# A change to a kernel

A Trainium2 kernel in raw Bass. Each change is traced through the code before it is run; then its result is given, and at the end why.

## The inputs

From the reference program:

~~~python
D_MODEL = 1024
BATCH = 1
SEQ = 1024
DEPTH = 1
HEAD_DIM = 64
FOX_HEADS = 8
DIL_GROUPS = ((128, 1), (512, 4), (2048, 16))
DIL_HEADS_PER_GROUP = 4
DIL_HEADS = DIL_HEADS_PER_GROUP * len(DIL_GROUPS)
D_FF = 4 * D_MODEL
ROPE_THETA = 500000.0
ROPE_DIM = HEAD_DIM // 4
Q_BLOCK = 128
EPS = 1e-6
NEG_INF = -1e30
FOX_W = FOX_HEADS * HEAD_DIM
DIL_W = DIL_HEADS * HEAD_DIM
DIL_OUT_W = DIL_HEADS_PER_GROUP * HEAD_DIM
IN_SPLIT_SIZES = (FOX_W, FOX_W, FOX_W, FOX_HEADS, DIL_W, DIL_W, DIL_W, D_MODEL, D_MODEL)
D_IN = sum(IN_SPLIT_SIZES)
kernel_name = 'hybrid_fox_dilated_gated_block'
_drawn_inputs = setup_inputs
def setup_inputs(seed: int = 0) -> dict:
    key = jax.random.key(seed)
    ks = jax.random.split(key, 12)
    f32 = jnp.float32
    def nrm(k, shape, fan_in):
        return jax.random.normal(k, shape, f32) * (fan_in ** -0.5)
    return {
        'x': jax.random.normal(ks[0], (BATCH, SEQ, D_MODEL), f32),
        'norm_attn_g': 1.0 + 0.02 * jax.random.normal(ks[1], (DEPTH, D_MODEL), f32),
        'w_in': nrm(ks[2], (DEPTH, D_MODEL, D_IN), D_MODEL),
        'b_forget': 2.0 + 0.5 * jax.random.normal(ks[3], (DEPTH, FOX_HEADS), f32),
        'w_branch_a': nrm(ks[4], (DEPTH, FOX_W, D_MODEL), FOX_W),
        'w_branch_b': nrm(ks[5], (DEPTH, DIL_OUT_W, D_MODEL), DIL_OUT_W),
        'w_out': nrm(ks[6], (DEPTH, D_MODEL, D_MODEL), D_MODEL),
        'norm_mlp_g': 1.0 + 0.02 * jax.random.normal(ks[7], (DEPTH, D_MODEL), f32),
        'w_up': nrm(ks[8], (DEPTH, D_MODEL, D_FF), D_MODEL),
        'w_down': nrm(ks[9], (DEPTH, D_FF, D_MODEL), D_FF),
        'norm_final_g': 1.0 + 0.02 * jax.random.normal(ks[10], (D_MODEL,), f32),
    }
def setup_inputs(seed=0):
    import zlib
    import numpy as np
    out = dict(_drawn_inputs(seed))
    spreads = {}
    factors = {'norm_attn_g': 6.822, 'norm_mlp_g': 8.932, 'norm_final_g': 8.483}
    for name, (base, spread) in spreads.items():
        noise = np.random.default_rng([zlib.crc32(name.encode()), seed]).standard_normal(out[name].shape)
        drawn = base * np.exp(spread * noise) if base else spread * noise
        out[name] = __import__('jax').numpy.asarray(drawn.astype(out[name].dtype))
    for name, factor in factors.items():
        out[name] = (out[name] * factor).astype(out[name].dtype)
    return out
~~~

## The kernel

This version passes the check below. Parts that the changes do not touch are left out, as marked.

~~~python
from contextlib import ExitStack
import concourse.bass as bass
from concourse import mybir
ALU = mybir.AluOpType
ACT = mybir.ActivationFunctionType
BF16 = mybir.dt.bfloat16
F32 = mybir.dt.float32
F32R = mybir.dt.float32r
AX_X = mybir.AxisListType.X
P = 128
D = 1024
S = 1024
KC = D // P
# ... lines 14 to 19 left out
DILATIONS = (1, 4, 16)
# ... lines 21 to 28 left out
FF_BLOCKS = 8
N_DIL = 2 * len(DILATIONS)
N_FOX = FOX_HEADS // 2
N_GATE = KC
CH0 = 1
CH_OUT = CH0 + 3 * (N_DIL + N_FOX + N_GATE)
PRIME = 1
STEPS = 16
MIX = N_DIL + N_FOX
def group_steps(t):
    if t == N_DIL:
# ... lines 40 to 47 left out
def dil_of(t):
    return DILATIONS[t // 2] if t < N_DIL else None
def column(G):
    t, s = divmod(G, STEPS)
    if t >= N_DIL:
# ... lines 53 to 63 left out
def tiles_of(G):
    return key_tiles(G // STEPS, G % STEPS // 2)
# ... lines 66 to 89 left out
def build(nc, x, g_attn, w_in, b_forget, w_branch, w_out, g_mlp, w_up, w_down, g_final, rope, out):
# ... lines 91 to 96 left out
    out_t = out.rearrange("(t p) d -> p t d", p=P)
    with ExitStack() as ctx:
        def sb(name, shape, dt):
            return ctx.enter_context(nc.sbuf_tensor(name, shape, dt))
        def sem(name):
            return ctx.enter_context(nc.semaphore(name))
# ... lines 103 to 105 left out
        raw = sb("raw", [P, 2, 1024], F32)
        wsp = sb("wsp", [P, 2, 2, 1024], F32R)
        tmp = sb("tmp", [P, 7, 1024], F32)
# ... lines 109 to 118 left out
        negmax = sb("negmax", [P, STEPS * MIX], F32)
        rowsum = sb("rowsum", [P, STEPS * MIX], F32)
        rowinv = sb("rowinv", [P, STEPS * MIX], F32)
        xstat = sb("xstat", [P, KC], F32)
        xrstd = sb("xrstd", [P, KC], F32)
# ... lines 124 to 127 left out
        PS = [ctx.enter_context(nc.psum_tensor(f"ps{i}", [P, 1024], F32)) for i in range(4)]
# ... lines 129 to 131 left out
        q_st = work[:, 6144:6912].rearrange("p (b s c) -> p b s c", b=3, s=2)
        pt = work[:, 8 * 1024:12 * 1024].rearrange("p (b s c) -> p b s c", b=2, s=2)
        alpha_nat = work[:, 11264:11456].rearrange("p (g i s h) -> p g i s h", g=3, i=8, s=2)
        alpha_st = work[0:8, 8192:8192 + 3072].rearrange("p (g c) -> p g c", g=3)
        k_raw, v_raw = tmp[:, 4, :], tmp[:, 5, :]
        rope_c, rope_s = tmp[:, 0, :], tmp[:, 1, :]
        psc = [PS[0], PS[1]]
        def psp(u, g):
            return (PS[0] if u <= N_DIL and g % 2 else PS[3])[:, HALF:2 * HALF]
        pso = PS[3][:, 0:HALF]
        lse_nat = tmp[:, 6, 0:96].rearrange("p (g c) -> p g c", g=3)
        top = tmp[:, 6, 96:128]
        lrow = [tmp[0:4, 0, :], tmp[0:4, 1, :], tmp[0:4, 3, :]]
        def q_raw(t):
            return tmp[:, 2 + t % 2, :]
        def probs(G):
            if G < STEPS * N_DIL:
                return tmp[:, 6, (G % 2) * 256:(G % 2 + 1) * 256]
            return tmp[:, G % 2, :]
        br_in = work[:, :].rearrange("p (s k c) -> p s k c", s=2, k=6)
        h_low = work[:, 0:8192].rearrange("p (s k c) -> p s k c", s=2, k=4)
        hid = hspl[:, :, 0:4, :]
        def mlp_in(part, k):
            return h_low[:, part, k, :] if k < 4 else hspl[:, part, k, :]
        og = keep[:, 0:6144].rearrange("p (g c) -> p g c", g=3)
        ob = keep[:, 6144:8192]
        kp = keep[:, :].rearrange("p (k c) -> p k c", k=KC)
        gate0 = (tmp[:, 4, :], tmp[:, 2, :])
        def x_tile(i):
            return keep[:, i * 1024:(i + 1) * 1024]
        forget = [x_tile(i)[0:FOX_HEADS] for i in range(4, 8)]
        def raw_at(n):
            return (raw[:, 1, :], raw[:, 0, :], tmp[:, 2, :], tmp[:, 4, :])[n % 4]
        def wsp_at(n, part):
            return (wsp[:, 1, part, :], wsp[:, 0, part, :], work[:, 8192 + part * 1024:9216 + part * 1024],
                    work[:, 10240 + part * 1024:11264 + part * 1024])[n % 4]
        def loaded_at(n):
            return ((w_in_s[1], 28 + n // 4), (w_in_s[0], 29 + n // 4), (w_in_s[2], 1 + n // 4),
                    (w_in_s[3], 1 + n // 4))[n % 4]
        def to_natural(g, copy, eng):
            eng.wait_ge(lt_done, g + 1)
            dst, src, dil = lrow[g], PS[g][0:4, :], DILATIONS[g]
            if dil > 1:
                dst = dst.rearrange("p (l r) -> p r l", r=dil)
                src = src.rearrange("p (r l) -> p r l", r=dil)
            copy(dst, src).then_inc(lt_out[g], 1)
        x_in = [sem(f"x_in{i}") for i in range(8)]
        small_in = sem("small_in")
        rope_in = sem("rope_in")
        xcol_in = [sem(f"xcol_in{i}") for i in range(2)]
        gfin_in = sem("gfin_in")
        w_in_s = [sem(f"w_loaded{i}") for i in range(4)]
        w_hi = sem("w_hi")
        w_lo = sem("w_lo")
# ... lines 186 to 234 left out
        at_done = sem("at_done")
        alpha_row = [sem(f"alpha_row{g}") for g in range(3)]
        spr_done = sem("spr_done")
        spr_out = sem("spr_out")
        comb_ok = sem("comb_ok")
# ... lines 240 to 243 left out
        mixed_ok = sem("mixed_ok")
        m_hi = sem("m_hi")
        m_lo = sem("m_lo")
        xct_done = sem("xct_done")
        xres = sem("xres")
        resid = sem("resid")
        sq_ok = sem("sq_ok")
        acc_ok = sem("acc_ok")
        mean_done = sem("mean_done")
        mean_out = sem("mean_out")
        rstd_ok = sem("rstd_ok")
        h_hi = sem("h_hi")
        h_lo = sem("h_lo")
        u_r = sem("u_r")
        u_sq = sem("u_sq")
        u_hi = sem("u_hi")
        u_lo = sem("u_lo")
        dn_even = sem("dn_even")
        dn_add = sem("dn_add")
        fsq = sem("fsq")
        facc = sem("facc")
        fmean = sem("fmean")
        fmean_out = sem("fmean_out")
        froot = sem("froot")
        frstd = sem("frstd")
        ft_done = sem("ft_done")
        y_ok = sem("y_ok")
        y_out = [sem(f"y_out{i}") for i in range(2)]
        block = ctx.enter_context(nc.Block())
        @block.sync
        def _(sp):
            def load_chunk(slot, src, dst=None):
                dst = raw[:, slot, :] if dst is None else dst
                n = src.shape[1] * src.shape[2]
                sp.dma_start(dst[:, 0:n].rearrange("p (k c) -> p k c", k=src.shape[1]), src).then_inc(w_in_s[slot], 16)
            for i in range(4):
                sp.dma_start(x_tile(i), x_t[:, i, :]).then_inc(x_in[i], 16)
            sp.dma_start(ga_g[:], g_attn).then_inc(small_in, 16)
            sp.dma_start(gm_g[:], g_mlp).then_inc(small_in, 16)
            sp.dma_start(bfor[0:FOX_HEADS, :], b_forget).then_inc(small_in, 16)
            load_chunk(0, w_in_v[:, :, COL_FA:COL_FA + P])
            for i in range(4, 8):
                sp.dma_start(x_tile(i), x_t[:, i, :]).then_inc(x_in[i], 16)
            load_chunk(1, w_in_v[:, :, COL_KB:COL_KB + P])
            sp.dma_start(tmp[:, 0:2, :], rope).then_inc(rope_in, 16)
            for c in range(2, CH_OUT):
                t, j = divmod(c - CH0, 3)
                t, j = {2: (MIX + 1, 0), 3: (MIX, 2), 4: (MIX + 1, 1)}.get(c - CH0 - 3 * MIX, (t, j))
                m = (t if t < N_DIL else t - N_DIL if t < MIX else t - MIX) * P
                cols = ((COL_KB, COL_QB, COL_VB) if t < N_DIL else (FOX_W, 0, 2 * FOX_W) if t < MIX
                        else (COL_GA, COL_GB, 0))
                src = w_br_v[:, :, m:m + P] if t >= MIX and j == 2 else w_in_v[:, :, cols[j] + m:cols[j] + m + P]
                sp.wait_ge(w_lo, c - 1)
                load_chunk(c % 2, src)
            def xcol(m):
                sp.dma_start(tmp[:, 5 + m % 2, :].rearrange("p (t c) -> p t c", t=8),
                             x_t[:, :, m * P:m * P + P]).then_inc(xcol_in[m % 2], 16)
            SLOT = (1, 0, 2, 3)
            sp.wait_ge(vt_done, 2 * MIX)
            sp.wait_ge(exp_done, STEPS * MIX)
            xcol(0)
            xcol(1)
            for n in range(4):
                sp.wait_ge(w_lo, CH_OUT - 1 + min(n, 1))
                load_chunk(SLOT[n], w_out_v[:, :, n * P:(n + 1) * P], raw_at(n))
            for n in range(KC):
                if n + 2 < KC:
                    sp.wait_ge(xct_done, n + 1)
                    xcol(n + 2)
                if n + 4 < KC:
                    sp.wait_ge(w_lo, CH_OUT + n + 1)
                    load_chunk(SLOT[n % 4], w_out_v[:, :, (n + 4) * P:(n + 5) * P], raw_at(n + 4))
            with sp.Fori(0, FF_BLOCKS) as b:
                for c in range(8):
                    sp.wait_ge(w_lo, b * 8 + (CH_OUT + KC + c - 4 + 1))
                    if c < 4:
                        src = w_up_v[:, :, bass.ds(b * 512 + c * P, P)]
                    else:
                        src = w_dn_v[:, bass.ds(b * 4, 4), (c - 4) * 256:(c - 3) * 256]
                    load_chunk(SLOT[c % 4], src, raw_at(c))
            sp.wait_ge(w_lo, CH_OUT + KC + 8 * FF_BLOCKS)
            sp.dma_start(tmp[:, 2, :], g_final).then_inc(gfin_in, 16)
            for i in range(8):
                sp.wait_ge(y_ok, i + 1)
                sp.dma_start(out_t[:, i, :], tmp[:, i % 2, :]).then_inc(y_out[i % 2], 16)
            for i in range(2):
                sp.wait_ge(y_out[i], 16 * 4)
        @block.gpsimd
        def _(pool):
            n = [0]
            def step(ins):
                n[0] += 1
                ins.then_inc(consts, 1)
            def settle():
                pool.wait_ge(consts, n[0])
            step(pool.memset(ident[:], 0.0))
            step(pool.memset(ident_b[:], 0.0))
            step(pool.memset(masks[:], 0.0))
            step(pool.memset(mean_w[:], 1.0 / D))
            step(pool.memset(eps_c[:], EPS))
            step(pool.memset(fbias[:], 0.0))
            step(pool.memset(fsel[:], 0.0))
            step(pool.memset(spread_f[:], 0.0))
            settle()
            for m in (ident, ident_b):
                step(pool.affine_select(out=m[:], in_=m[:], compare_op=ALU.not_equal, fill=1.0, base=0,
                                        pattern=[[-1, P]], channel_multiplier=1))
            step(pool.affine_select(out=masks[:, 0, :], in_=masks[:, 0, :], compare_op=ALU.is_ge, fill=NEG,
                                    base=0, pattern=[[-1, P]], channel_multiplier=1))
            step(pool.affine_select(out=masks[:, 1, :], in_=masks[:, 1, :], compare_op=ALU.is_ge, fill=NEG,
                                    base=0, pattern=[[1, P]], channel_multiplier=-1))
            step(pool.affine_select(out=masks[:, 2, :], in_=masks[:, 2, :], compare_op=ALU.is_ge, fill=NEG,
                                    base=0, pattern=[[-1, P]], channel_multiplier=1))
            settle()
# ... lines 358 to 370 left out
        def _(pe):
# ... lines 372 to 394 left out
            for half in range(2):
# ... lines 396 to 406 left out
                if half == 0:
                    pe.wait_ge(w_lo, 1)
# ... lines 409 to 413 left out
            ins.then_inc(w_used, 1)
            def project(u, g, a, b):
                c = CH0 + 3 * u + g // 2
                cols = slice((g % 2) * HALF, (g % 2 + 1) * HALF)
                if a == 0:
                    after(pe, raw_out, 6 * u + g - (1 if u <= N_DIL and g else 0))
                    pe.wait_ge(w_lo, c + 1)
                for n in range(a, b):
                    k, (wp, mp) = n // 3, ((0, 0), (0, 1), (1, 0))[n % 3]
                    ins = pe.matmul(psp(u, g), wsp[:, c % 2, wp, k * P:(k + 1) * P], hspl[:, mp, k, cols],
                                    start=(n == 0), stop=(n == 23), skip_group_check=True)
                if b == 24:
                    ins.then_inc(w_used if g % 2 else half_done, 1)
            def project_part(G, part):
                t, s = divmod(G, STEPS)
                if t < MIX:
                    for g, steps in enumerate(group_steps(t)):
                        if s in steps:
                            per = 24 // len(steps)
                            a = (s - steps[0]) * per
                            project(t + 1, g, a + per * part // 3, a + per * (part + 1) // 3)
            def scores(G):
                t, s = divmod(G, STEPS)
                h = s % 2
# ... lines 438 to 443 stand in the diff
                base = tiles[0][0]
                end = tiles[-1][0] + 1 - base
                for c0 in range(0, end, 4):
                    n = min(4, end - c0)
                    o = ps[:, c0 * P:(c0 + n) * P]
                    kc = slice((base + c0) * P, (base + c0 + n) * P)
                    ops = [(q_st[:, G % 3, 0, :], k_st[t % 2][h][:, kc], o),
                           (q_st[:, G % 3, 1, :], k_st[t % 2][h][:, kc], o)]
                    if t >= N_DIL:
                        ops.append((fsel[:, 2 * (t - N_DIL) + h, :], fbias[:, kc], o))
                    for j, mask in tiles:
                        if mask and c0 <= j - base < c0 + n:
                            a = (j - base) * P
                            ops.append((ident_b[:], MASK[mask], ps[:, a:a + P]))
                    for m, (lt, rh, oo) in enumerate(ops):
                        ins = pe.matmul(oo, lt, rh, start=(m == 0), stop=(m == len(ops) - 1), skip_group_check=True)
                ins.then_inc(qk_done, 1)
            def transposes(G):
                pe.wait_ge(exp_done, G + 1)
                if G % STEPS == 1:
                    pe.wait_ge(v_lo, 2 * (G // STEPS) + 2)
                for n, (a, b) in enumerate(units_of(G)):
                    u = units_before(G) + n
                    after(pe, pt_lo, u - 1)
# ... lines 468 to 474 left out
            def values(G):
                t, s = divmod(G, STEPS)
# ... lines 477 to 488 left out
            def value_transposes(t):
                pe.wait_ge(raw_out, 6 * t + 6)
                pe.wait_ge(pt_lo, units_before(STEPS * t + 1))
# ... lines 492 to 495 left out
            def mixer_steps(first, last):
                for G in range(first, last + 4):
# ... lines 498 to 511 left out
                    if G % STEPS == 1 and G < last:
                        value_transposes(G // STEPS)
            for g in range(6):
                project(0, g, 0, 24)
            pe.wait_ge(fz_ok, 1)
            mixer_steps(0, STEPS * N_DIL)
            project(N_DIL + 1, 0, 0, 8)
            pe.wait_ge(lse_ok, 1)
            pe.wait_ge(exp_done, STEPS * N_DIL)
            pe.wait_ge(pt_lo, STEPS * N_DIL)
            lse_v = rowsum[:, 0:96].rearrange("p (g i c) -> p g i c", g=3, i=8)
            for g in range(3):
                for i in range(8):
                    ins = pe.transpose(PS[g][0:4, i * P:(i + 1) * P], lse_v[:, g, i, :], ident[:])
                ins.then_inc(lt_done, 1)
            project(N_DIL + 1, 0, 8, 16)
            pe.wait_ge(ote_done, 8 * N_DIL)
            for g in range(3):
                pe.wait_ge(lt_out[g], 1)
                for i in range(8):
                    ins = pe.transpose(pso[:, g * 32 + i * 4:g * 32 + i * 4 + 4], lrow[g][:, i * P:(i + 1) * P],
                                       ident[0:4, 0:4])
            ins.then_inc(ln_done, 1)
            project(N_DIL + 1, 0, 16, 24)
            pe.wait_ge(alpha_lo, 1)
            for g in range(3):
                for i in range(8):
                    ins = pe.transpose(PS[g][0:8, i * P:(i + 1) * P],
                                       alpha_nat[:, g, i, :, :].rearrange("p s h -> p (s h)").bitcast(F32), ident[:])
# ... lines 541 to 549 stand in the diff
                for half in range(2):
# ... lines 551 to 557 stand in the diff
            pe.wait_ge(pt_lo, units_before(STEPS * MIX))
            pe.wait_ge(ote_done, 8 * MIX)
            def branches(c):
                split_products(PS[2], w_of(c), lambda part, k: br_in[:, part, k, :], 4)
                split_products(PS[3], lambda part, k: wsp[:, c % 2, part, (4 + k) * P:(5 + k) * P],
                               lambda part, k: br_in[:, part, 4 + k, :], 2).then_inc(w_used, 1)
            C = CH0 + 3 * MIX
            pe.wait_ge(w_lo, C + 3)
            split_products(PS[0], w_of(C + 2), h_at, KC).then_inc(w_used, 1)
            pe.wait_ge(w_lo, C + 4)
            pe.wait_ge(br_lo, 6)
            pe.wait_ge(raw_out, 6 * MIX + 4)
            branches(C + 3)
            pe.wait_ge(w_lo, C + 5)
            split_products(PS[1], w_of(C + 4), h_at, KC).then_inc(w_used, 1)
            pe.wait_ge(w_lo, C + 6)
            pe.wait_ge(gmul, 2 + PRIME)
            branches(C + 5)
            with pe.Fori(1, N_GATE // 2) as it:
                for n in range(6):
                    m, j = divmod(n, 3)
                    c = CH0 + 3 * MIX + n
                    if j < 2:
                        pe.wait_ge(sig_ok, it * 4 + 2 * m + PRIME)
                        pe.wait_ge(w_lo, it * 6 + (c + 1))
                        split_products(PS[j], w_of(c), h_at, KC).then_inc(w_used, 1)
                    else:
                        pe.wait_ge(gmul, it * 4 + 2 * m + PRIME)
                        pe.wait_ge(w_lo, it * 6 + (c + 1))
# ... lines 587 to 589 left out
            def x_chunk(n):
# ... lines 591 to 595 left out
                for t in range(8):
                    ins = pe.transpose(PS[2 + n % 2][:, t * P:(t + 1) * P], tmp[:, 5 + n % 2, t * P:(t + 1) * P],
# ... lines 598 to 600 left out
            for n in range(KC):
                if n >= 1:
                    x_chunk(n)
                pe.wait_ge(w_lo, CH_OUT + n + 1)
# ... lines 605 to 611 left out
            def mean_square():
                pe.wait_ge(acc_ok, KC + 1)
                pe.wait_ge(xres, KC)
                for half in range(2):
                    cols = slice(half * HALF, (half + 1) * HALF)
                    ins = pe.matmul(PS[2][:, cols], mean_w[:], tmp[:, 3, cols], start=True, stop=True)
                ins.then_inc(mean_done, 1)
            def mlp_block(b, first):
                for j in range(4):
# ... lines 621 to 627 left out
                    pe.wait_ge(w_lo, b * 8 + (CH_OUT + KC + j + 1))
# ... lines 629 to 635 left out
                for m, hidden in [(0, (0, 1, 2)), (1, (0, 1, 2)), (0, (3,)), (1, (3,))] + [(m, (0, 1, 2, 3))
                                                                                      for m in range(2, 8)]:
                    if hidden[0] == 0:
                        if m % 2 == 0:
                            pe.wait_ge(w_lo, b * 8 + (CH_OUT + KC + 4 + m // 2 + 1))
# ... lines 641 to 657 left out
            with pe.Fori(1, FF_BLOCKS) as b:
                mlp_block(b, False)
            pe.wait_ge(facc, KC)
            for i in range(8):
                ins = pe.matmul(PS[0][:, i:i + 1], tmp[:, 3, i * P:(i + 1) * P], mean_w[:, 0:1], start=True, stop=True)
# ... lines 663 to 670 left out
        def _(act):
# ... lines 672 to 678 left out
            def split_hi(c, wait=0):
                act.wait_ge(w_in_s[c % 2], 16 * (c // 2 + 1))
                after(act, w_used, c - 1)
                act.copy(wsp[:, c % 2, 0, :], raw[:, c % 2, :]).then_inc(w_hi, 1)
# ... lines 683 to 726 left out
            def raw_evacuate(u, g):
# ... lines 728 to 730 left out
                elif g == 2:
                    after(act, q_lo, 2 * STEPS * (u - 1))
                elif g == 4:
                    after(act, vt_done, 2 * u)
                    if u < N_DIL:
# ... lines 736 to 746 left out
            def k_stack(u, h):
                act.wait_ge(raw_out, 6 * u + 2)
                if u < N_DIL:
                    act.wait_ge(roped, 16 * u + 8)
                after(act, qk_done, STEPS * (u - 1))
                row = 64 * h
                act.copy(ordered(k_st[u % 2][h][row:row + 64], u), natural(k_raw[row:row + 64], u)).then_inc(k_hi, 1)
            def q_tile(G):
                t, s = divmod(G, STEPS)
                act.wait_ge(raw_out, 6 * t + 4)
                if t < N_DIL:
# ... lines 758 to 764 left out
            def values_hi(t):
                for bank in range(2):
                    act.wait_ge(vt_done, 2 * t + bank + 1)
                    after(act, pv_done, STEPS * t)
                    act.copy(v_nat[:, 4 * bank:4 * bank + 4, :, 0, :],
                             PS[2][:, bank * HALF:(bank + 1) * HALF].rearrange("p (t h d) -> p t h d", t=4, h=2)
                             ).then_inc(v_hi, 1)
            def exps(G):
                n = len(tiles_of(G))
                c = column(G)
                act.wait_ge(max_done, G + 1)
                after(act, tr_done, units_before(G - 1))
                act.activation(probs(G)[:, 0:n * P], psc[G % 2][:, 0:n * P], ACT.Exp,
                               bias=negmax[:, c:c + 1], accum_out=rowsum[:, c:c + 1]).then_inc(exp_done, 1)
            def probs_hi(G):
                for n, (a, b) in enumerate(units_of(G)):
                    u = units_before(G) + n
                    act.wait_ge(tr_done, u + 1)
                    after(act, pv_done, G - 1)
                    act.copy(pt[:, G % 2, 0, a * P:b * P],
                             PS[2][:, (u % 2) * HALF:(u % 2) * HALF + (b - a) * P]).then_inc(pt_hi, 1)
            def out_part(G):
                c = column(G)
                act.wait_ge(pv_done, G + 1)
                act.wait_ge(inv_done, G + 1)
                after(act, on_done, G - 1)
                act.activation(o_part[:, G % 2, :], pso[:, (G % 2) * P + HD:(G % 2 + 1) * P], ACT.Copy,
# ... lines 792 to 797 stand in the diff
                    dst = tile_tokens(og[:, t // 2, (t % 2) * 1024:(t % 2 + 1) * 1024], t, tile)
                else:
                    dst = keep[:, (t - N_DIL) * 1024 + tile * P:(t - N_DIL) * 1024 + (tile + 1) * P]
                act.copy(dst, tile_view(pso[:, 256:256 + P], t)).then_inc(ote_done, 1)
            def mixer_steps(first, last):
                for G in range(first, last + 4):
                    t, s = divmod(G, STEPS)
                    if group_out(t, s) is not None and G < last:
                        raw_evacuate(t + 1, group_out(t, s))
                    if s == 0 and G > first:
                        raw_evacuate(t, 5 if t < MIX else 3)
                    if G % 2 and G - 5 >= first:
                        out_store((G - 5) // 2)
                    if first <= G - 3 < last:
                        out_part(G - 3)
                    if G < last and G + 2 < STEPS * MIX:
                        q_tile(G + 2)
                    if G < last:
                        exps(G)
                    if first <= G - 1 < last:
                        probs_hi(G - 1)
                    if G < last:
                        if s == 1:
                            values_hi(t)
                        if s == (0 if t == N_DIL else 2):
# ... lines 823 to 831 left out
                                split_hi(CH0 + 3 * t + 6)
            raw_evacuate(0, 0)
            raw_evacuate(0, 1)
            split_hi(3)
            raw_evacuate(0, 2)
            k_stack(0, 0)
            k_stack(0, 1)
            raw_evacuate(0, 3)
            split_hi(4)
            raw_evacuate(0, 4)
            q_tile(0)
            q_tile(1)
            raw_evacuate(0, 5)
            mixer_steps(0, STEPS * N_DIL)
            act.wait_ge(exp_done, STEPS * N_DIL)
            act.wait_ge(inv_done, STEPS * N_DIL)
            act.activation(rowsum[:, 0:96], rowsum[:, 0:96], ACT.Ln).then_inc(ln_ok, 1)
            to_natural(1, lambda dst, src: act.copy(dst, src), act)
            raw_evacuate(N_DIL + 1, 0)
            act.wait_ge(lsub_ok, 1)
            act.activation(lse_nat, lse_nat, ACT.Exp).then_inc(lexp_ok, 1)
            act.wait_ge(alpha_f, 1)
            act.copy(alpha_nat[:, :, :, 0, :], lse_nat.rearrange("p g (i h) -> p g i h", i=8)).then_inc(alpha_hi, 1)
            for g in (1, 2):
# ... lines 856 to 862 stand in the diff
            for k in range(6):
                src = keep[:, k * 1024:(k + 1) * 1024] if k < 4 else ob[:, (k - 4) * 1024:(k - 3) * 1024]
                act.copy(br_in[:, 0, k, :], src).then_inc(br_hi, 1)
            C = CH0 + 3 * MIX
            split_hi(C + 3)
            act.wait_ge(raw_out, 6 * MIX + 4)
            for x in gate0:
                act.activation(x, x, ACT.Sigmoid).then_inc(sig_ok, 1)
            for n, gate in ((2, 0), (3, None), (4, 1), (5, None)):
                act.wait_ge(w_used, C + n + 1)
                if gate is not None:
                    act.activation(tmp[:, gate, :], PS[gate][:], ACT.Sigmoid).then_inc(sig_ok, 1)
                split_hi(C + n + 2)
            def gates(it, last):
                for n in range(6):
                    m, j = divmod(n, 3)
                    c = CH0 + 3 * MIX + n
                    if j < 2:
                        act.wait_ge(w_used, it * 6 + (c + 1))
                        act.wait_ge(mixed_ok, it * 2 + m + PRIME)
                        act.activation(tmp[:, j, :], PS[j][:], ACT.Sigmoid).then_inc(sig_ok, 1)
                    if last and n == 5:
                        for k in range(KC - 1):
                            act.wait_ge(mixed_ok, k + 1 + PRIME)
# ... lines 887 to 889 left out
                    act.copy(wsp[:, c % 2, 0, :], raw[:, c % 2, :]).then_inc(w_hi, 1)
# ... lines 891 to 895 left out
            def split_hi2(n, b=None):
                loaded, count = loaded_at(n)
                if b is None:
                    act.wait_ge(loaded, 16 * count)
                    act.wait_ge(w_used, CH_OUT + max(n - 3, 0))
                else:
                    act.wait_ge(loaded, b * 32 + 16 * count)
                    act.wait_ge(w_used, b * 8 + (CH_OUT + n - 3))
# ... lines 904 to 908 left out
            for n in range(KC):
# ... lines 910 to 913 left out
                if n == KC - 1:
                    act.wait_ge(w_used, CH_OUT + KC)
# ... lines 916 to 922 left out
                act.activation(tmp[:, 1, :], kp[:, n, :], ACT.Square).then_inc(sq_ok, 1)
            act.wait_ge(mean_done, 1)
            act.wait_ge(acc_ok, KC + 1)
            act.activation(tmp[:, 1, :], PS[2][:], ACT.Sqrt, bias=eps_c[:]).then_inc(mean_out, 1)
            def mlp_block(b, last):
                for j in range(4):
# ... lines 929 to 932 left out
                    act.activation(tmp[:, 1, :], tmp[:, 0, :], ACT.Square).then_inc(u_sq, 1)
                    act.wait_ge(u_sq, b * 4 + (j + 1) + PRIME)
                    act.wait_ge(w_used, b * 8 + (CH_OUT + KC))
                    act.copy(hid[:, 0, j, :], tmp[:, 1, :]).then_inc(u_hi, 1)
                for j in range(4, 8):
                    if not last or j + 3 < 8:
                        split_hi2(KC + j + 3, b)
                    if last:
                        if j == 4:
                            act.wait_ge(u_sq, FF_BLOCKS * 4 + PRIME)
                        for m in (2 * j - 8, 2 * j - 7):
# ... lines 944 to 946 left out
                            act.activation(tmp[:, 0, :], kp[:, m, :], ACT.Square).then_inc(fsq, 1)
            with act.Fori(0, FF_BLOCKS - 1) as b:
                mlp_block(b, False)
            mlp_block(FF_BLOCKS - 1, True)
# ... lines 951 to 953 left out
        def _(dve):
# ... lines 955 to 961 left out
            def split_lo(c, half=None):
                cols = slice(0, 1024) if half is None else slice(half * HALF, (half + 1) * HALF)
                dve.wait_ge(w_hi, c + 1)
                ins = dve.tensor_tensor(wsp[:, c % 2, 1, cols], raw[:, c % 2, cols],
                                        wsp[:, c % 2, 0, cols].bitcast(F32), ALU.subtract)
                if half != 0:
                    ins.then_inc(w_lo, 1)
            for half in range(2):
                h4 = slice(4 * half, 4 * half + 4)
                dve.wait_ge(x_sq, 4 * half + 4)
                dve.tensor_scalar(xstat[:, h4], xstat[:, h4], 1.0 / D, EPS, ALU.mult, ALU.add).then_inc(x_st, 1)
                dve.wait_ge(x_root, half + 1)
                dve.reciprocal(xrstd[:, h4], xstat[:, h4]).then_inc(x_rs, 1)
                dve.wait_ge(x_rs, half + 1)
                for i in range(4):
                    t = 4 * half + i
                    dve.tensor_scalar(x_tile(t), x_tile(t), xrstd[:, t:t + 1], None, ALU.mult).then_inc(x_scaled, 1)
# ... lines 979 to 982 left out
                for c in range(KC):
# ... lines 984 to 987 left out
                    dve.scalar_tensor_tensor(out=hspl[:, 1, c, cols], in0=bank, scalar=ga_g[:, c:c + 1],
                                             in1=hspl[:, 0, c, cols].bitcast(F32), op0=ALU.mult,
# ... lines 990 to 1002 left out
            link(dve.tensor_tensor_scan(fc, fo, fz, 0.0, ALU.mult, ALU.add))
            dve.wait_ge(consts, N_CONST)
            link(dve.tensor_scalar(fbias[0:H8, :], fc, -1.0, None, ALU.mult))
            link(dve.scalar_tensor_tensor(out=fz, in0=fc, scalar=-1.0, in1=fbias[0:H8, :], op0=ALU.mult,
# ... lines 1007 to 1012 left out
            def rotate(u, which, half, n):
# ... lines 1014 to 1022 left out
                else:
                    dve.wait_ge(roped, 16 * u + 8 * which + 4 * half + n)
                    if n == 1:
                        ins = dve.tensor_tensor(x, x, rope_c[:, cols], ALU.mult)
                    elif n == 2:
                        ins = dve.tensor_tensor(other, other, rope_s[:, cols], ALU.mult)
# ... lines 1029 to 1036 left out
            def q_tile(G):
                t, s = divmod(G, STEPS)
                row = 64 * (s % 2)
                dve.wait_ge(q_hi, 2 * G + 2)
                for dst in (0, 64):
                    dve.scalar_tensor_tensor(out=tile_view(q_st[dst:dst + 64, G % 3, 1, :], t),
                                             in0=tile_tokens(q_raw(t)[row:row + 64], t, s // 2), scalar=QSCALE,
                                             in1=tile_view(q_st[row:row + 64, G % 3, 0, :].bitcast(F32), t),
                                             op0=ALU.mult, op1=ALU.subtract).then_inc(q_lo, 1)
# ... lines 1046 to 1069 left out
            def outs(G):
                i, h = divmod(G, 2)
# ... lines 1072 to 1075 left out
                dve.scalar_tensor_tensor(out=o_nat[:, i % 2, h * HD:(h + 1) * HD],
                                         in0=pso[:, h * P:h * P + HD], scalar=rowinv[:, c:c + 1],
                                         in1=o_part[:, h, :], op0=ALU.mult, op1=ALU.add).then_inc(on_done, 1)
            def side_work(G):
                t, s = divmod(G, STEPS)
# ... lines 1081 to 1084 left out
                for s0, s1, c in ((1, 1, 3 * t + 4) if t == N_DIL else (3, 4, 3 * t + 4), (8, 8, 3 * t + 5),
# ... lines 1086 to 1091 left out
                if u < N_DIL:
                    jobs += [lambda n=n: rotate(u, n // 8, n // 4 % 2, n % 4) for n in ROTATE_OPS.get(s, ())]
                return jobs
            def mixer_steps(first, last):
                for G in range(first, last + 3):
                    t, s = divmod(G, STEPS)
# ... lines 1098 to 1107 left out
                    if G < last and G + 2 < STEPS * MIX:
# ... lines 1109 to 1123 left out
            mixer_steps(0, STEPS * N_DIL)
            dve.wait_ge(ln_ok, 1)
            dve.tensor_tensor(rowsum[:, 0:96], rowsum[:, 0:96], negmax[:, 0:96], ALU.subtract).then_inc(lse_ok, 1)
            for g in (0, 2):
                to_natural(g, lambda dst, src: dve.tensor_copy(dst, src), dve)
            dve.wait_ge(ln_done, 1)
            link(dve.tensor_copy(lse_nat, pso[:, 0:96].rearrange("p (g c) -> p g c", g=3)))
            link(dve.tensor_tensor(top, lse_nat[:, 0, :], lse_nat[:, 1, :], ALU.max))
            link(dve.tensor_tensor(top, top, lse_nat[:, 2, :], ALU.max))
            for g in range(3):
                ins = dve.tensor_tensor(lse_nat[:, g, :], lse_nat[:, g, :], top, ALU.subtract)
            ins.then_inc(lsub_ok, 1)
            dve.wait_ge(lexp_ok, 1)
            link(dve.tensor_tensor(top, lse_nat[:, 0, :], lse_nat[:, 1, :], ALU.add))
            link(dve.tensor_tensor(top, top, lse_nat[:, 2, :], ALU.add))
            link(dve.reciprocal(top, top))
            for g in range(3):
                ins = dve.tensor_tensor(lse_nat[:, g, :], lse_nat[:, g, :], top, ALU.mult)
            ins.then_inc(alpha_f, 1)
            dve.wait_ge(alpha_f, 1)
            dve.wait_ge(alpha_hi, 1)
            dve.tensor_tensor(alpha_nat[:, :, :, 1, :], lse_nat.rearrange("p g (i h) -> p g i h", i=8),
                              alpha_nat[:, :, :, 0, :].bitcast(F32), ALU.subtract).then_inc(alpha_lo, 1)
            dve.wait_ge(at_done, 3)
# ... lines 1148 to 1160 stand in the diff
                    else:
                        ins.then_inc(comb_ok, 1)
            mixer_steps(STEPS * N_DIL, STEPS * MIX)
            for k in range(6):
                src = keep[:, k * 1024:(k + 1) * 1024] if k < 4 else ob[:, (k - 4) * 1024:(k - 3) * 1024]
                dve.wait_ge(br_hi, k + 1)
                dve.tensor_tensor(br_in[:, 1, k, :], src, br_in[:, 0, k, :].bitcast(F32), ALU.subtract).then_inc(br_lo, 1)
            C = CH0 + 3 * MIX
            split_lo(C + 3)
            for n in range(2, 6):
                if n in (3, 5):
                    m = n // 4
                    pair = (gate0, (tmp[:, 0, :], tmp[:, 1, :]))[m]
                    dve.wait_ge(w_used, C + n + 1)
                    dve.wait_ge(sig_ok, 2 * m + 2 + PRIME)
                    for a in range(2):
                        dve.tensor_tensor(pair[a], pair[a], PS[2 + a][:], ALU.mult).then_inc(gmul, 1)
                    dve.wait_ge(gmul, 2 * m + 2 + PRIME)
                    dve.tensor_tensor(kp[:, m, :], pair[0], pair[1], ALU.add).then_inc(mixed_ok, 1)
                split_lo(C + n + 2)
            def mixed_lo(c):
                dve.wait_ge(m_hi, c + 1)
                dve.tensor_tensor(hspl[:, 1, c, :], kp[:, c, :], hspl[:, 0, c, :].bitcast(F32), ALU.subtract).then_inc(m_lo, 1)
            def gates(it, last):
                for n in range(6):
                    m, j = divmod(n, 3)
# ... lines 1187 to 1190 left out
                    if j == 2:
                        dve.wait_ge(w_used, it * 6 + (c + 1))
                        for a in range(2):
                            dve.wait_ge(sig_ok, it * 4 + (2 * m + a + 1) + PRIME)
                            dve.tensor_tensor(tmp[:, a, :], tmp[:, a, :], PS[2 + a][:], ALU.mult).then_inc(gmul, 1)
                        dve.wait_ge(gmul, it * 4 + (2 * m + 2) + PRIME)
                        a0 = it * 2048 + m * 1024
                        dve.tensor_tensor(keep[:, a0:a0 + 1024] if last else keep[:, bass.ds(a0, 1024)], tmp[:, 0, :], tmp[:, 1, :],
                                          ALU.add).then_inc(mixed_ok, 1)
                    dve.wait_ge(w_hi, it * 6 + (c + 3))
                    dve.tensor_tensor(wsp[:, c % 2, 1, :], raw[:, c % 2, :], wsp[:, c % 2, 0, :].bitcast(F32),
                                      ALU.subtract).then_inc(w_lo, 1)
# ... lines 1203 to 1206 left out
            def split_lo2(n, b=0):
                dve.wait_ge(w_hi, b * 8 + (CH_OUT + n + 1))
                dve.tensor_tensor(wsp_at(n, 1), raw_at(n), wsp_at(n, 0).bitcast(F32), ALU.subtract).then_inc(w_lo, 1)
            dve.memset(tmp[:, 3, :], 0.0).then_inc(acc_ok, 1)
            split_lo2(2)
            for n in range(KC):
                split_lo2(n + 3)
                dve.wait_ge(w_used, CH_OUT + n + 1)
                dve.wait_ge(xres, n + 1)
                dve.tensor_tensor(kp[:, n, :], kp[:, n, :], PS[n % 2][:], ALU.add).then_inc(resid, 1)
                for c in (n,) if n < 4 else (4, 5, 6, 7) if n == KC - 1 else ():
                    dve.wait_ge(h_hi, c + 1)
                    dve.scalar_tensor_tensor(out=mlp_in(1, c), in0=kp[:, c, :], scalar=gm_g[:, c:c + 1],
                                             in1=mlp_in(0, c).bitcast(F32), op0=ALU.mult,
# ... lines 1221 to 1223 left out
                dve.tensor_tensor(tmp[:, 3, :], tmp[:, 3, :], tmp[:, 1, :], ALU.add).then_inc(acc_ok, 1)
            dve.wait_ge(mean_out, 1)
            dve.reciprocal(tmp[:, 3, :], tmp[:, 1, :]).then_inc(rstd_ok, 1)
            dve.wait_ge(rstd_ok, 1)
            def mlp_block(b, last):
                for j in range(4):
                    split_lo2(KC + j + 3, b)
                    dve.wait_ge(w_used, b * 8 + (CH_OUT + KC + j + 1))
                    dve.wait_ge(u_sq, b * 4 + j + PRIME)
                    dve.scalar_tensor_tensor(out=tmp[:, 0, :], in0=PS[j % 2][:], scalar=0.0, in1=tmp[:, 3, :],
                                             op0=ALU.max, op1=ALU.mult).then_inc(u_r, 1)
                    dve.wait_ge(u_hi, b * 4 + (j + 1))
                    dve.tensor_tensor(hid[:, 1, j, :], tmp[:, 1, :], hid[:, 0, j, :].bitcast(F32),
                                      ALU.subtract).then_inc(u_lo, 1)
                if last:
                    link(dve.memset(tmp[:, 3, :], 0.0))
                for j in range(4, 8):
                    if not last or j + 3 < 8:
                        split_lo2(KC + j + 3, b)
                    for m in (2 * j - 8, 2 * j - 7):
                        if m % 2:
                            dve.wait_ge(w_used, b * 8 + (CH_OUT + KC + 4 + m // 2 + 1))
                        else:
                            dve.wait_ge(dn_even, b * 4 + (m // 2 + 1))
                        dve.tensor_tensor(kp[:, m, :], kp[:, m, :], PS[2 + m % 2][:], ALU.add).then_inc(dn_add, 1)
                        if last:
                            dve.wait_ge(fsq, m + 1)
                            if m:
                                dve.wait_ge(facc, m)
                            dve.tensor_tensor(tmp[:, 3, :], tmp[:, 3, :], tmp[:, 0, :], ALU.add).then_inc(facc, 1)
            with dve.Fori(0, FF_BLOCKS - 1) as b:
                mlp_block(b, False)
            mlp_block(FF_BLOCKS - 1, True)
            dve.wait_ge(fmean, 1)
            dve.tensor_scalar(xstat[:], PS[0][:, 0:8], EPS, None, ALU.add).then_inc(fmean_out, 1)
            dve.wait_ge(froot, 1)
            dve.reciprocal(xrstd[:], xstat[:]).then_inc(frstd, 1)
            dve.wait_ge(frstd, 1)
            dve.wait_ge(gfin_in, 16)
            for i in range(8):
                dve.wait_ge(ft_done, i + 1)
                if i >= 2:
                    dve.wait_ge(y_out[i % 2], 16 * (i // 2))
                dve.scalar_tensor_tensor(out=tmp[:, i % 2, :], in0=PS[1 + i % 3][:], scalar=xrstd[:, i:i + 1],
                                         in1=tmp[:, 2, :], op0=ALU.mult, op1=ALU.mult).then_inc(y_ok, 1)
def kernel(**inputs):
    import numpy as np
    import concourse.bacc as bacc
    from concourse.bass_utils import run_bass_kernel_spmd
    f = {k: np.asarray(v) for k, v in inputs.items()}
    half = HD // 8
    inv = np.power(np.float32(500000.0), -np.arange(half, dtype=np.float32) * np.float32(2.0) / np.float32(2 * half))
    ang = np.arange(S, dtype=np.float32)[None, :] * inv.astype(np.float32)[:, None]
    rope = np.zeros((P, 2, S), np.float32)
    rope[:, 0] = 1.0
    for h in range(2):
        for part in range(2):
            rows = slice(h * HD + part * half, h * HD + (part + 1) * half)
            rope[rows, 0] = np.cos(ang)
            rope[rows, 1] = np.sin(ang) * (1.0 if part else -1.0)
    arrays = {
        "x": np.ascontiguousarray(f["x"][0]),
        "g_attn": np.ascontiguousarray(f["norm_attn_g"][0].reshape(KC, P).T),
        "w_in": np.ascontiguousarray(f["w_in"][0]),
        "b_forget": np.ascontiguousarray(f["b_forget"][0].reshape(FOX_HEADS, 1)),
        "w_branch": np.concatenate([f["w_branch_a"][0], f["w_branch_b"][0]], axis=0),
        "w_out": np.ascontiguousarray(f["w_out"][0]),
        "g_mlp": np.ascontiguousarray(f["norm_mlp_g"][0].reshape(KC, P).T),
        "w_up": np.ascontiguousarray(f["w_up"][0]),
        "w_down": np.ascontiguousarray(f["w_down"][0]),
        "g_final": np.ascontiguousarray(np.broadcast_to(f["norm_final_g"], (P, D))),
# ... lines 1295 to 1303 left out
~~~

## The check

Each version is built for the chip and then run in the instruction-level simulator with its race detector on. The run must end, and the outputs must be finite and agree with the reference within bounds. A version can fail by a data race, a semaphore race, a deadlock, NaN or inf, wrong values, a read of memory that it has not written, or a refusal by the build. The simulator fills memory that was never written with NaN and refuses most reads of bytes that still belong to an earlier tile.

## Change 1, to the kernel above

~~~diff
--- before.py
+++ after.py
@@ -438,6 +438,8 @@
                 tiles = tiles_of(G)
                 if s < 2:
                     pe.wait_ge(k_lo, 2 * t + s + 1)
+                if G == STEPS * N_DIL + 1:
+                    pe.wait_ge(spr_out, 6)
                 pe.wait_ge(q_lo, 2 * G + 2)
                 after(pe, exp_done, G - 1)
                 ps = psc[G % 2]
@@ -541,9 +543,8 @@
                 ins.then_inc(at_done, 1)
             pe.wait_ge(spread_ok, 1)
             for n in range(6):
-                pair, g = divmod(n, 3)
-                if n < 4:
-                    project(N_DIL + 1, 1, 6 * n, 6 * n + 6)
+                g, pair = divmod(n, 2)
+                project(N_DIL + 1, 1, 4 * n, 4 * n + 4)
                 pe.wait_ge(alpha_row[g], 1)
                 if n >= 2:
                     pe.wait_ge(spr_out, n - 1)
@@ -551,7 +552,7 @@
                     cols = slice(half * HALF, (half + 1) * HALF)
                     ins = pe.matmul(PS[n % 2][:, cols], spread[0:8, pair, :], alpha_st[:, g, cols], start=True, stop=True)
                 ins.then_inc(spr_done, 1)
-            pe.wait_ge(spr_out, 6)
+            pe.wait_ge(spr_out, 5)
             pe.wait_ge(fbias_ok, 1)
             mixer_steps(STEPS * N_DIL, STEPS * MIX)
             pe.wait_ge(exp_done, STEPS * MIX)
@@ -792,6 +793,8 @@
                                scale=rowinv[:, c:c + 1]).then_inc(op_done, 1)
             def out_store(i):
                 act.wait_ge(ot_done, i + 1)
+                if i == 8 * N_DIL:
+                    act.wait_ge(comb_ok, 1)
                 act.wait_ge(pv_done, min(2 * i + 3, STEPS * (N_DIL if i < 8 * N_DIL else MIX)))
                 t, tile = divmod(i, 8)
                 if t < N_DIL:
@@ -856,7 +859,6 @@
                 act.wait_ge(at_done, 3)
                 act.copy(alpha_st[:, g, :], PS[g][0:8, :]).then_inc(alpha_row[g], 1)
             raw_evacuate(N_DIL + 1, 1)
-            act.wait_ge(comb_ok, 1)
             mixer_steps(STEPS * N_DIL, STEPS * MIX)
             act.wait_ge(pv_done, STEPS * MIX)
             act.wait_ge(ote_done, 8 * MIX)
@@ -1148,13 +1150,13 @@
             dve.tensor_copy(alpha_st[:, 0, :], PS[0][0:8, :]).then_inc(alpha_row[0], 1)
             dve.wait_ge(ote_done, 8 * N_DIL)
             for n in range(6):
-                pair, g = divmod(n, 3)
+                g, pair = divmod(n, 2)
                 dve.wait_ge(spr_done, n + 1)
                 dst = ob[:, pair * 1024:(pair + 1) * 1024]
                 one = dst if g == 0 else tmp[:, 6, :]
-                dve.tensor_tensor(one, PS[n % 2][:], og[:, g, pair * 1024:(pair + 1) * 1024], ALU.mult).then_inc(spr_out, 1)
-                dve.wait_ge(spr_out, n + 1)
+                dve.tensor_tensor(one, PS[pair][:], og[:, g, pair * 1024:(pair + 1) * 1024], ALU.mult).then_inc(spr_out, 1)
                 if g > 0:
+                    dve.wait_ge(spr_out, n + 1)
                     ins = dve.tensor_tensor(dst, dst, one, ALU.add)
                     if n < 5:
                         link(ins)
~~~

### Trace

1. The hunks, in order.
   - PE `scores`: adds a wait `spr_out >= 6` at G == STEPS*N_DIL+1 = 97.
   - PE spread loop: `g, pair = divmod(n, 2)` replaces `pair, g = divmod(n, 3)`, and `project(N_DIL+1, 1, 4n, 4n+4)` now runs on all six trips. This touches PS[0], PS[1], the upper half of PS[3], `alpha_row`, `spr_out` and `w_used`.
   - PE after the loop: the `spr_out` wait falls from 6 to 5.
   - ACT `out_store`: adds a wait on `comb_ok` at i == 48.
   - ACT before the fox mixer: the `comb_ok` wait is removed.
   - DVE combine loop: same reordering, `PS[pair]` replaces `PS[n % 2]`, and the self-wait on `spr_out` moves under `if g > 0`.

2. Index agreement. PE trips n=0..5 give (g,pair) = (0,0),(0,1),(1,0),(1,1),(2,0),(2,1). The PE writes `PS[n % 2]` with `spread[0:8, pair, :]` and `alpha_st[:, g, cols]`. The DVE reads `PS[pair]`, and pair equals n % 2 on every trip. Both sides agree on bank and on product.

3. Projection slices. The old slices were 6n..6n+6 for n<4, 24 in total. The new ones are 0-4, 4-8, ..., 20-24, also 24. `start` falls at n=0 and `stop` at 23; b == 24 occurs on trip 5, so `w_used` still rises once. With u=7 > N_DIL=6, `psp` gives PS[3][:, HALF:], which is neither PS[0] nor PS[1]. ACT's `raw_evacuate(N_DIL + 1, 1)` comes after both of ACT's alpha copies, so postponing the end of this projection holds back no `alpha_row`. No cycle arises here.

4. PS[0] and PS[1] still hold something when the loop begins. Just before it, the PE transposes `alpha_nat` into `PS[g][0:8, i*P:(i+1)*P]` for g=0,1,2, so rows 0-7 of PS[0], PS[1], PS[2] carry alpha. The readers are:
   - DVE: `dve.tensor_copy(alpha_st[:, 0, :], PS[0][0:8, :]).then_inc(alpha_row[0], 1)`;
   - ACT, for g=1 and then 2: `act.copy(alpha_st[:, g, :], PS[g][0:8, :]).then_inc(alpha_row[g], 1)`, each after `at_done >= 3`.
   
   The question is which wait keeps each spread matmul off a bank until its reader has finished.

5. Old order. Trip 0 waited `alpha_row[0]` and wrote PS[0], whose reader is that DVE copy. Trip 1 waited `alpha_row[1]` and wrote PS[1], whose reader is the ACT copy. The wait for the operand also guarded the bank.

6. New order, trip 0: g=0, wait `alpha_row[0]`, write PS[0]. This is guarded.
   Trip 1: g=0, pair=1, so `pe.wait_ge(alpha_row[0], 1)` is already met; `if n >= 2` is false, so `spr_out` is not waited on. The matmuls then write both halves of PS[1], all 128 partitions. The ACT copy of g=1 reads PS[1][0:8, :], all 1024 columns. The wait on `alpha_row[1]` comes first at n=2, after these writes have issued.

7. Other possible orders between the ACT copy and trip 1:
   - `project(7, 1, 0, 4)` has a == 0 and waits on `raw_out` near 43 (the body of `after` is not printed) and on `w_lo`. ACT's increment for `raw_evacuate(N_DIL + 1, 0)` precedes the alpha copies, and the next, `raw_evacuate(N_DIL + 1, 1)`, needs this projection finished; it cannot be what is waited on.
   - `project(7, 1, 4, 8)` has a = 4 and b = 8, so no wait.
   - `spread_ok`: its increment is not printed. ACT's lines between the alpha copies and `raw_evacuate` are all printed and hold no such increment; nor does anything on DVE between `at_done` and the alpha copy.
   - `alpha_row[0]` comes from DVE, whose printed waits there are `alpha_f`, `alpha_hi` and `at_done`, all earlier than ACT's g=1 copy.
   
   Nothing orders the two accesses.

8. How close they come: the PE needs only DVE's copy of 1024 columns, two spread matmuls and four projection matmuls before writing PS[1]. ACT's copy starts on the same `at_done >= 3` and is of similar length. Whichever finishes first, no semaphore enforces it. The Trainium skill's PSUM page says the hardware does not arbitrate two engines in one bank and quadrant; a TensorE write against a ScalarE read there is a collision, and the read can return wrong data. If the matmul wins, `alpha_st[:, 1, :]` also takes spread values instead of alpha.

9. Reuse within the loop. Trip 2 rewrites PS[0] after `spr_out >= 1` and trip 3 rewrites PS[1] after `spr_out >= 2`; trips 4 and 5 wait for 3 and 4. Each matches the DVE read of the same bank two trips back. Trips 2-5 also come after `alpha_row[1]`, and alpha in PS[2] is not overwritten here.

10. Leaving at 5. `spr_out >= 5` means DVE has read PS[0] for n=4, so `scores(96)` may write PS[0]. `scores(97)` writes PS[1], and the new wait for 6 precedes its matmuls. DVE reaches 6 without needing anything from G=97, so there is no deadlock.

11. DVE dependences. Trips 0 and 1 write separate `dst` slices of `ob` and read nothing back. Trip 2 writes `tmp[:, 6, :]`, waits `spr_out >= 3`, then reads `dst` from trip 0; all three increments come from DVE, so 3 covers trip 0. Reuse of `one` is preceded by `link(ins)` for n<5, whose body is not printed but whose use is unchanged in kind. `comb_ok` rises once, at n=5.

12. The moved `comb_ok`. ACT's fox `out_store` writes `keep[:, 0:...]`, which aliases `og`. The first such store is i=48, and the wait precedes `act.copy(dst, ...)`. Earlier ACT fox writes go to `tmp[:, 0..1]`, `pt`, `o_part` and the q and k buffers. `pt` aliases `alpha_st`, but `probs_hi(96)` waits on `tr_done` from PE transposes issued after the spread matmuls, and matmuls complete in program order. That closes, and DVE does not need ACT's store to reach `comb_ok`.

13. Weighing. The reordering is consistent in indices, counts and the late waits. The one fault met is at trip 1: PS[1] is written under `alpha_row[0]` while ACT's alpha copy from PS[1] has no order with it. Wrong values could follow from it, but the unordered access comes first. The forecast is that the race detector reports a data race on PS[1] between the PE spread matmul and the ACT copy.

Verdict before the run: it fails with a data race (chance of passing: 4 in 100).

### Result

The version failed with a data race.

~~~text
PsumBankConflict: PSUM bank conflict (core 0): PE WRITE(ps1) and the earlier Activation READ(ps1) both use PSUM bank 2, partitions 0-31, and nothing orders them: the earlier instruction is Activation instruction #659 and engine PE is only synchronized with Activation instructions through #658.
Prior Instruction I-9674 : ACT TensorCopy wait:S[at_done]>=3 out=[dt.float32r@work_set+9216:[[12288, 8], [1, 1024]]] in=[dt.float32@ps1_set:[[1024, 8], [1, 1024]]]  update:S[alpha_row1]++1
Current Instruction I-3393 :  PE Matmult wait:S[alpha_row0]>=1 out=[dt.float32@ps1_set:[[1024, 128], [1, 512]]] in=[dt.float32r@work_set+8192:[[12288, 8], [1, 512]], dt.float32r@spread_set+128:[[256, 8], [1, 128]]] start_tensor_calc=True stop_tensor_calc=True tile_size=(32, 128) tile_position=(0, 0) 
~~~

## Trying a fix

Steps 6 and 7 found this fault. Activation #659, I-9674, copies rows 0-7 of `ps1` and raises `alpha_row1`; PE I-3393 writes `ps1` after only `alpha_row0`. Trip 1, with g=0 and pair=1, must also wait for `alpha_row[1]`.

~~~diff
--- before.py
+++ after.py
@@ -546,5 +546,5 @@
                 g, pair = divmod(n, 2)
                 project(N_DIL + 1, 1, 4 * n, 4 * n + 4)
-                pe.wait_ge(alpha_row[g], 1)
+                pe.wait_ge(alpha_row[max(g, pair)], 1)
                 if n >= 2:
                     pe.wait_ge(spr_out, n - 1)
~~~

The indices waited on become 0, 1, 1, 1, 2, 2. Trip 1 now follows ACT's read of PS[1], and trip 0 has already waited for its operand, `alpha_row[0]`. ACT's copy needs only `at_done >= 3`, raised before the loop, so no cycle appears. No count changes. The remaining risk is a second fault hidden in left-out fox code, now that ACT enters it before `comb_ok`; the printed accesses show none. Chance of passing: 90 in 100.

The patched version passed the check.

The run confirms that the wait on `alpha_row[1]` at trip 1 closes the race; the patched version was not run on a chip. The patch cures the fault and keeps the whole reordering. It gives up the overlap of trip 1's spread matmuls with ACT's g=1 copy, which was the race. The other five trips wait as in change 1. A wait on `alpha_row[1]` ahead of the loop would also serve, but would hold trip 0 too.

## Why change 1 failed

The deciding rule is on the Trainium skill's page on PSUM: a TensorE write and a ScalarE read of one bank and quadrant must be ordered. Before the change, `pair, g = divmod(n, 3)` made g equal to the index of the PSUM tensor, `n % 2`, on the first two trips, so the operand's wait protected that tensor's banks as well. By that page an overlap on a chip raises `PSUM_COLLISION` and the read may return wrong data.

The trace in hindsight. The forecast was right, and step 6 decided it. Recounted: (g, pair) runs (0,0) to (2,1), the slices total 24, and `spr_out >= n - 1` gives 1, 2, 3, 4 on trips 2 to 5.

Step 8 leaves out four projection matmuls: trip 0's `project(7, 1, 0, 4)` also stands before the write of PS[1], so there are eight. Step 12's list of ACT's earlier fox writes is incomplete: before store 48, `values_hi` also writes `v_nat` and `exps` writes `rowsum`. None of this bears on the verdict.

Step 7 rested partly on left-out lines, the body of `after` and the increment of `spread_ok`; the message confirms its conclusion that neither orders the pair. Step 11 relied on the unprinted body of `link`. The patched version keeps this reordering and passes, so the simulator raised nothing against the exit at 5 or the moved `comb_ok` wait. The trace named no second fault.

To carry over. When a loop that reuses PSUM banks is reordered, check that each bank's first write is ordered, by its own wait or an earlier one, after other engines' earlier accesses to the same bank and quadrants; a wait on the operand may have protected the bank only because both used the same index.
